# A change to a kernel

A Trainium2 kernel in raw Bass. Each change is traced through the code before it is run; then its result is given, and at the end why.

## The inputs

From the reference program:

~~~python
D_MODEL = 1024
BATCH = 1
SEQ = 256
DEPTH = 2
A_QK_DIM = 64
A_V_DIM = 2 * A_QK_DIM
A_WIDTH = D_MODEL // 2
A_HEADS = A_WIDTH // A_V_DIM
Q_BLOCK = 128
ROPE_THETA = 10000.0
POOL_WINDOWS = (2, 4, 8, 16)
B_WIDTH = D_MODEL // 2
POOL_GROUP = B_WIDTH // len(POOL_WINDOWS)
AB_IN = 3 * A_WIDTH + B_WIDTH
C_DIM = 128
C_HEADS = D_MODEL // C_DIM
C_IN = 4 * D_MODEL
CHUNK = 64
D_FF = ((8 * D_MODEL // 3 + 255) // 256) * 256
ALPHA = (2 * DEPTH) ** 0.25
BETA = (8 * DEPTH) ** -0.25
LN_EPS = 1e-5
N_AB = (DEPTH + 1) // 2
N_C = DEPTH // 2
kernel_name = "diffattn_pool_hgrn2_macaron_deepnorm"
_drawn_inputs = setup_inputs
def setup_inputs(seed: int = 0) -> dict:
    key = jax.random.key(seed)
    ks = jax.random.split(key, 20)
    def n(k, shape, s):
        return jax.random.normal(k, shape, jnp.float32) * s
    x = n(ks[0], (BATCH, SEQ, D_MODEL), 1.0)
    offsets = jax.random.randint(ks[1], (BATCH, 1), 0, 4096, dtype=jnp.int32)
    positions = offsets + jnp.arange(SEQ, dtype=jnp.int32)[None, :]
    return {
        "x": x,
        "positions": positions,
        "ln_gain": 1.0 + n(ks[2], (DEPTH, 3, D_MODEL), 0.05),
        "ln_bias": n(ks[3], (DEPTH, 3, D_MODEL), 0.02),
        "ffn1_w_in": n(ks[4], (DEPTH, D_MODEL, 2 * D_FF), D_MODEL ** -0.5),
        "ffn1_w_out": n(ks[5], (DEPTH, D_FF, D_MODEL), BETA * D_FF ** -0.5),
        "ffn2_w_in": n(ks[6], (DEPTH, D_MODEL, 2 * D_FF), D_MODEL ** -0.5),
        "ffn2_w_out": n(ks[7], (DEPTH, D_FF, D_MODEL), BETA * D_FF ** -0.5),
        "ab_w_in": n(ks[8], (N_AB, D_MODEL, AB_IN), D_MODEL ** -0.5),
        "ab_w_o": n(ks[9], (N_AB, A_WIDTH + B_WIDTH, D_MODEL), BETA * (A_WIDTH + B_WIDTH) ** -0.5),
        "diff_lambda": n(ks[10], (N_AB, 4, A_QK_DIM), 0.1),
        "diff_subln": 1.0 + n(ks[11], (N_AB, A_V_DIM), 0.05),
        "pool_w": n(ks[12], (N_AB, len(POOL_WINDOWS), POOL_GROUP, POOL_GROUP), POOL_GROUP ** -0.5),
        "pool_scale": 1.0 + n(ks[13], (N_AB, B_WIDTH), 0.1),
        "c_w_in": n(ks[14], (N_C, D_MODEL, C_IN), D_MODEL ** -0.5),
        "c_w_o": n(ks[15], (N_C, D_MODEL, D_MODEL), BETA * D_MODEL ** -0.5),
        "c_norm": 1.0 + n(ks[16], (N_C, C_DIM), 0.05),
        "hgrn_gamma": n(ks[17], (DEPTH, D_MODEL), 0.1),
    }
def setup_inputs(seed=0):
    import zlib
    import numpy as np
    out = dict(_drawn_inputs(seed))
    spreads = {}
    factors = {'diff_subln': 5.021, 'pool_scale': 2.676, 'c_norm': 5.266, 'hgrn_gamma': 8.0}
    for name, (base, spread) in spreads.items():
        noise = np.random.default_rng([zlib.crc32(name.encode()), seed]).standard_normal(out[name].shape)
        drawn = base * np.exp(spread * noise) if base else spread * noise
        out[name] = __import__('jax').numpy.asarray(drawn.astype(out[name].dtype))
    for name, factor in factors.items():
        out[name] = (out[name] * factor).astype(out[name].dtype)
    return out
~~~

## The kernel

This version passes the check below. Parts that the changes do not touch are left out, as marked.

~~~python
from contextlib import ExitStack
import concourse.bass as bass
from concourse import mybir
ALU = mybir.AluOpType
ACT = mybir.ActivationFunctionType
AX = mybir.AxisListType
F32 = mybir.dt.float32
F32R = mybir.dt.float32r
I32 = mybir.dt.int32
U8 = mybir.dt.uint8
P = 128
D = 1024
SEQ = 256
TT = SEQ // P
KB = D // P
# ... lines 16 to 23 left out
RAW = 3
RING = 6
# ... lines 26 to 32 left out
SM_SCALE = 64 ** -0.5
# ... lines 34 to 44 left out
def build(nc, x, positions, ln_gain, ln_bias, ffn1_w_in, ffn1_w_out, ffn2_w_in, ffn2_w_out, ab_w_in, ab_w_o,
          diff_lambda, diff_subln, pool_w, pool_scale, c_w_in, c_w_o, c_norm, hgrn_gamma, consts, out):
    with ExitStack() as ctx:
# ... lines 48 to 55 left out
        xT_hi = sb("xT_hi", [P, KB, SEQ], F32R)
# ... lines 57 to 60 left out
        ln_gb = sb("ln_gb", [P, 2, D])
# ... lines 62 to 78 left out
        ssq = sb("ssq", [P, 2, 8])
        kq_own = sb("kq_own", [P, 2, TT, 2])
        pos_i = sb("pos_i", [P, TT], I32)
        psum = ctx.enter_context(nc.psum_tensor("psum", [P, 8, 512], F32))
        bank = [psum[:, i] for i in (0, 1, 4, 5, 2, 3, 6, 7)]
        pair = [psum[:, 2 * i:2 * i + 2] for i in (0, 2, 1, 3)]
        Y = [bank[0:2], bank[2:4]]
        G = bank[4:6]
# ... lines 87 to 91 left out
        chunk_done = [sem(f"chunk_done{t}") for t in range(TT)]
        silu_ready, hid_ready, hidT_done, hidT_hi, hidT_lo = (
            sem("silu_ready"), sem("hid_ready"), sem("hidT_done"), sem("hidT_hi_ready"), sem("hidT_lo_ready"))
        y_done, var_ready, rstd_ready, x_ready = sem("y_done"), sem("var_ready"), sem("rstd_ready"), sem("x_ready")
# ... lines 96 to 98 left out
        S = {n: sem(n) for n in (
            "ab_tables_landed", "pool_tables_landed", "angles_ready", "sincos_ready", "lambda_products", "lambda_exps",
            "rope_done", "u_ready", "v_ready", "qkT_done", "qkT_ready",
            "scores_done", "maxima_ready", "probs_ready", "weights_ready", "weightsT_done", "weightsT_ready", "o_done",
# ... lines 103 to 118 stand in the diff
            if name in ORDER:
                phases[name] = at
                at += n
        N_UNITS = at
        AHEAD = 3
        FFN = {"F0": (0, ffn1_w_in, ffn1_w_out), "F1": (0, ffn2_w_in, ffn2_w_out),
# ... lines 125 to 130 left out
        CHUNKS_BEFORE, n = {}, 0
# ... lines 132 to 151 left out
        def region(a, *shape):
            n = 1
            for s in shape:
                n *= s
            v = arena[:, a:a + n]
            if len(shape) == 2:
                v = v.rearrange("p (a b) -> p a b", a=shape[0])
            if len(shape) == 3:
                v = v.rearrange("p (a b c) -> p a b c", a=shape[0], b=shape[1])
            return v
# ... lines 162 to 182 left out
        wts = [ln_gb[:, 0, 0:256].rearrange("p (h k) -> p h k", h=2),
               ln_gb[:, 0, 512:1024].rearrange("p (h k) -> p h k", h=2)]
        wT = [ln_gb[:, 1, 0:256].rearrange("p (h b f) -> p h b f", h=2, b=1),
              ln_gb[:, 1, 512:1024].rearrange("p (h b f) -> p h b f", h=2, b=2)]
        score = [pair[0][:, :, 0:2 * P].rearrange("p c (h k) -> p c h k", h=2),
                 pair[1].rearrange("p c (h k) -> p c h k", h=2)]
# ... lines 189 to 196 stand in the diff
        levels_both = psum[:, 4:8].rearrange("p (t b) f -> p t b f", b=2)
        state = region(6912, P)
        kq_tmp = region(8192, 2, P)
        klT = region(7040, P)
        o_hi_heads = region(7168, TT, 512)
        stage = region(4096, N_DECAY + NL, P)
        gam = region(1536, 2, D)
        lb_tmp = region(7168, D)
        o_half = [ffn_tok[:].rearrange("p a t f -> p (a t f)").rearrange("p (t f) -> p t f", t=TT), o_hi_heads]
        LV = [pair[1], pair[3]]
        Y_MIX = {"AB": [bank[4:6], bank[0:2]], "C": [bank[4:6], bank[2:4]]}
        @block.sync
        def _(sp):
            def load_gate_up(n, n_static, w, kh, c):
                load_halves(n, n_static, w, kh, 2, 0, c)
            def load_halves(n, n_static, w, kh, parts, g0, c):
                if not (type(n) is int and n < RAW):
                    sp.wait_ge(lo_ready, n - RAW + 1)
                dst = raw[:, n_static % RAW].rearrange("p (k g f) -> p k g f", k=4, g=2)
                src = w.rearrange("(k p) (g f) -> p k g f", p=P, g=parts)
                for g in range(2):
                    sp.dma_start(dst[:, :, g], src[:, 4 * kh:4 * kh + 4, g0 + g, bass.ds(c * FC, FC)]
                                 ).then_inc(raw_landed[n_static % RAW], 16)
# ... lines 220 to 224 left out
            for name in ORDER:
                s0 = phases[name]
                if name in FFN:
                    layer, w_in, w_out = FFN[name]
# ... lines 229 to 247 left out
                else:
                    w_in, w_out, order = ((ab_w_in[0], ab_w_o[0], AB_CHUNKS) if name == "AB"
                                          else (c_w_in[0], c_w_o[0], C_CHUNKS))
# ... lines 251 to 265 stand in the diff
                        load_rows(n, n, w_out, m)
            scaled = 4 * len(ORDER) - 4
            for t, parts in ((0, 2), (1, 4)):
                for cs in columns(parts):
                    scaled += 1
                    sp.wait_ge(x_ready, scaled)
# ... lines 272 to 274 left out
        def _(act):
            steps = [0]
            def step(ins):
                steps[0] += 1
                ins.then_inc(act_step, 1)
                act.wait_ge(act_step, steps[0])
            def split_hi(n, i=None):
                slot, use = n % RAW, n // RAW
                if n >= N_UNITS:
                    return
                if i is None:
                    act.wait_ge(raw_landed[slot], 32 * (use + 1))
                    if n >= RING:
                        used, value, _ = used_by[n - RING]
                        act.wait_ge(used, value)
                else:
                    used, value, per_iteration = used_by[n - RING]
                    act.wait_ge(raw_landed[slot], i * (32 * RING // RAW) + 32 * (use + 1))
                    act.wait_ge(used, i * per_iteration + value)
                nc.scalar.copy(w_hi[:, n % RING], raw[:, slot]).then_inc(hi_ready, 1)
            def xT_split(m, t):
                for h in range(2):
                    act.wait_ge(xT_done, 4 * m + 2 * t + h + 1)
                    nc.scalar.copy(xT_hi[:, 4 * h:4 * h + 4, t * P:(t + 1) * P],
                                   T[h].rearrange("p (k f) -> p k f", k=4)).then_inc(xT_hi_ready, 1)
            def ffn_silu(name, t, c, g):
                act.wait_ge(chunk_done[t], c + (CHUNKS_BEFORE[name] + 1))
                nc.scalar.activation(ffn_tok[:, 0, t], g[:, 0:FC], ACT.Silu).then_inc(silu_ready, 1)
# ... lines 303 to 351 left out
            def mix_ab(m):
# ... lines 353 to 362 left out
                for i in range(4):
                    act.wait_ge(S["qkT_done"], i + 1)
                    nc.scalar.activation((qT, kT)[i // 2][:, :, (i % 2) * P:(i % 2 + 1) * P],
                                         bank[i].rearrange("p (h f) -> p h f", h=4), ACT.Copy,
                                         scale=(SM_SCALE, 1.0)[i // 2]).then_inc(S["qkT_ready"], 1)
# ... lines 368 to 386 left out
                for g in range(4):
                    act.wait_ge(S["poolT_done"], g // 2 + 1)
                    nc.scalar.activation(xT_hi[:, 4 + g], bank[4 + g // 2][:, (g % 2) * SEQ:(g % 2 + 1) * SEQ],
                                         ACT.Copy, scale=cols[:, 2 + g:3 + g]).then_inc(S["poolT_hi"], 1)
# ... lines 391 to 396 left out
                for t in range(TT):
                    act.wait_ge(S["oT_done"], t + 1)
                    nc.scalar.activation(xT_hi[:, 0:4, t * P:(t + 1) * P],
                                         bank[2 + t].rearrange("p (h f) -> p h f", h=4),
                                         ACT.Copy, scale=cols[:, 0:1]).then_inc(S["oT_hi"], 1)
                split_hi(s0 + AHEAD + 11)
            def exps(it):
# ... lines 404 to 407 left out
                for c in range(2):
                    for h in range(2):
                        ins = nc.scalar.activation(probs[t][:, c, h], score[t][:, c, h], ACT.Exp,
                                                   bias=sm_max[:, t, c, h:h + 1],
                                                   accum_out=sm_sum[:, t, c, 2 * hp + h:2 * hp + h + 1])
                ins.then_inc(S["probs_ready"], 1)
            def u_copy(t):
                act.wait_ge(chunk_done[t], CHUNKS_BEFORE["AB"] + 4)
                nc.scalar.copy(u_tok[:, t], G[t]).then_inc(S["u_ready"], 1)
# ... lines 417 to 421 left out
            def squares(t):
                act.wait_ge(S["o_done"], t + 1)
                for h in range(HEADS_A):
                    col = 4 * t + h
                    ins = nc.scalar.activation(arena[:, 4096 + col * P:4096 + (col + 1) * P],
                                               T[t][:, h * P:(h + 1) * P], ACT.Square,
                                               accum_out=ssq[:, 0, col:col + 1])
# ... lines 429 to 493 stand in the diff
                step(nc.scalar.activation(logf, logf, ACT.Ln))
                if g >= 2:
                    act.wait_ge(S["exponents_done"], 4 * (g - 1))
                nc.scalar.copy(hT_hi[:, par].rearrange("p (t f) -> p t f", t=TT), logf).then_inc(S["logf_hi"], 1)
            def head_kqT(hd):
                act.wait_ge(S["kqT_done"], hd + 1)
                if hd >= 2:
# ... lines 501 to 513 stand in the diff
                act.wait_ge(S["state_done"], hd + 1)
                nc.scalar.copy(state, bank[0][:, 0:P]).then_inc(S["state_ready"], 1)
            def head_squares(hd):
                act.wait_ge(S["head_done"], hd + 1)
                for t in range(TT):
# ... lines 519 to 524 stand in the diff
                                     scale=cols[:, 1:2]).then_inc(S["headT_hi"], 1)
            act.dma_start(ident[:], consts[:, C_ID:C_ID + P]).then_inc(const_landed, 16)
            act.dma_start(x_tok[:, 0], x[0, 0:P]).then_inc(x_landed[0], 16)
            split_hi(0)
            xT_split(0, 0)
# ... lines 530 to 539 left out
        def _(dve):
            steps = [0]
            def step(ins):
                steps[0] += 1
                ins.then_inc(dve_step, 1)
                dve.wait_ge(dve_step, steps[0])
            def split_lo(n, i=None):
                if n >= N_UNITS:
                    return
                dve.wait_ge(hi_ready, n + 1 if i is None else i * RING + (n + 1))
                nc.vector.tensor_tensor(w_lo[:, n % RING], raw[:, n % RAW], w_hi[:, n % RING].bitcast(F32),
                                        ALU.subtract).then_inc(lo_ready, 1)
            def xT_split(m, t):
                for h in range(2):
                    dve.wait_ge(xT_hi_ready, 4 * m + 2 * t + h + 1)
                    dst = (slice(None), slice(4 * h, 4 * h + 4), slice(t * P, (t + 1) * P))
                    nc.vector.tensor_tensor(xT_lo[dst], T[h].rearrange("p (k f) -> p k f", k=4),
                                            xT_hi[dst].bitcast(F32), ALU.subtract).then_inc(xT_lo_ready, 1)
# ... lines 558 to 589 left out
            def norm(name, t):
                norm_stats(name, t)
                norm_gain(name, t)
                norm_scale(name, t)
# ... lines 594 to 769 left out
            def weights(it):
                hp, t = it // 2, it % 2
                hs = slice(2 * hp, 2 * hp + 2)
# ... lines 773 to 791 left out
            def lower_bound_args():
# ... lines 793 to 796 left out
                nc.vector.tensor_tensor(g1, g1, lb_tmp, ALU.subtract).then_inc(S["bound_args"], 1)
            def lower_bound(part):
# ... lines 799 to 801 left out
                step(nc.vector.tensor_tensor(total, g0, g1, ALU.add))
                step(nc.vector.reciprocal(total, total))
                nc.vector.tensor_tensor(g0, total, g0, ALU.mult)
                step(nc.vector.tensor_tensor(g1, total, g1, ALU.mult))
            def mix_c(m):
# ... lines 807 to 872 stand in the diff
                nc.vector.tensor_tensor(lo, logf, hi.bitcast(F32), ALU.subtract).then_inc(S["logf_lo"], 1)
            def head_factors(hd):
                dve.wait_ge(S["kqT_ready"], hd + 1)
                dve.wait_ge(S["decays_ready"], 2 * hd + 1)
# ... lines 877 to 879 left out
                for l, half in enumerate(LEVELS):
                    if l == 3:
                        dve.wait_ge(S["decays_ready"], 2 * hd + 2)
# ... lines 883 to 888 left out
            def head_scores(hd):
                if hd:
                    dve.wait_ge(S["head_done"], hd)
# ... lines 892 to 900 left out
                for l, t in order:
# ... lines 902 to 905 left out
                    ins = nc.vector.copy_predicated(scT[:, t], level_mask[:, l],
                                                    levels_both[:, t, l // 4, (l % 4) * P:(l % 4 + 1) * P])
                    if l < NL - 1:
                        steps[0] += 1
                        written[t] = steps[0]
# ... lines 911 to 926 stand in the diff
                src = xT_hi[:, 2 * p:2 * p + 2].rearrange("p h f -> p (h f)")
                nc.vector.scalar_tensor_tensor(out=dst, in0=bank[0], scalar=cols[:, 1:2], in1=src.bitcast(F32),
                                               op0=ALU.mult, op1=ALU.subtract).then_inc(S["headT_lo"], 1)
            split_lo(0)
# ... lines 931 to 941 left out
        def _(pool):
            steps = [0]
            def step(ins):
                steps[0] += 1
                ins.then_inc(pool_step, 1)
                pool.wait_ge(pool_step, steps[0])
            step(nc.gpsimd.memset(mhalf[:], -0.5))
            def load_gb(n):
                l, j = divmod(n, 3)
                for a, src in enumerate((ln_gain, ln_bias)):
                    pool.dma_start(ln_gb[:, a], src[l, j:j + 1].to_broadcast([P, D])).then_inc(gb_landed, 16)
            def norm(n):
                for t in range(TT):
                    pool.wait_ge(var_ready, 2 * n + t + 1)
                    nc.gpsimd.tensor_tensor(rstd[:, t:t + 1], veps[:, t:t + 1], mhalf[:, 0:1], ALU.pow
                                            ).then_inc(rstd_ready, 1)
# ... lines 958 to 1004 left out
        def _(pe):
# ... lines 1006 to 1113 left out
            def mix_ab(m):
# ... lines 1115 to 1145 left out
                def out_rows(t, i, ks=(0, 1), hs=(0, 1)):
                    j = OUT_UNITS["AB"][i]
                    ts = slice(t * P, (t + 1) * P)
                    rows(u0 + i, None, t, lambda k: xT_hi[:, 2 * j + k, ts], lambda k: xT_lo[:, 2 * j + k, ts],
                         i == 0, i == 3, t == TT - 1, Y_MIX["AB"], ks, hs)
# ... lines 1151 to 1214 left out
                out_rows(1, 3, hs=(0,))
                if m + 1 < len(ORDER):
                    xT(m + 1, 0)
                out_rows(1, 3, hs=(1,))
# ... lines 1219 to 1291 stand in the diff
            def head_kqT(hd):
# ... lines 1293 to 1301 stand in the diff
                for a, src in enumerate((k_tok, q_tok)):
                    for t in range(TT):
                        ins = nc.tensor.transpose(bank[0][:, (2 * a + t) * P:(2 * a + t + 1) * P], src[:, t, hs],
                                                  ident[:])
                ins.then_inc(S["kqT_done"], 1)
            def head_exponents(hd):
                g, hs = hd // 2, slice((hd % 2) * P, (hd % 2 + 1) * P)
                pe.wait_ge(S["logf_lo"], g + 1)
# ... lines 1310 to 1317 stand in the diff
                        nc.tensor.matmul(dst, hi[:, t, hs], rhs, start=True, stop=False)
# ... lines 1319 to 1325 stand in the diff
                        if (t, l) == (0, 3):
                            pe.wait_ge(S["factors_ready"], 2 * hd + 2)
                        ins = nc.tensor.matmul(LV[t][:, l // 4, (l % 4) * P:(l % 4 + 1) * P],
# ... lines 1329 to 1356 stand in the diff
                    for t in range(TT):
                        ins = nc.tensor.transpose(bank[0][:, (2 * h + t) * P:(2 * h + t + 1) * P],
                                                  o_half[hh // 4][:, t, (hh % 4) * P:(hh % 4 + 1) * P], ident[:])
                ins.then_inc(S["headT_done"], 1)
# ... lines 1361 to 1385 left out
    for half in LEVELS:
# ... lines 1387 to 1412 left out
~~~

## The check

Each version is built for the chip and then run in the instruction-level simulator with its race detector on. The run must end, and the outputs must be finite and agree with the reference within bounds. A version can fail by a data race, a semaphore race, a deadlock, NaN or inf, wrong values, a read of memory that it has not written, or a refusal by the build. The simulator fills memory that was never written with NaN and refuses most reads of bytes that still belong to an earlier tile.

## Change 1, to the kernel above

~~~diff
--- before.py
+++ after.py
@@ -103,16 +103,20 @@
             "eps_ready", "o_squares", "o_rms", "o_ready", "oT_done", "oT_hi", "oT_lo",
             "dT_done", "dT_ready", "poolT_done", "poolT_hi", "poolT_lo",
             "c_tables_landed", "gamma_landed", "bound_args", "bound_exps", "bound_ready",
-            "qf_sigmoids", "q_ready", "f_ready", "logf_hi", "logf_lo", "val_ready", "gate_sigmoid", "gate_ready",
+            "qf_sigmoids", "q_ready", "f_ready", "logf_hi", "logf_lo", "val_ready", "gate_ready",
             "kqT_done", "kqT_ready", "exponents_done", "decays_ready", "factors_ready",
             "levels_done", "head_scores_ready", "klT_done", "klT_ready", "state_done", "state_ready",
-            "head_done", "head_squares", "head_rms", "head_ready", "headT_done", "headT_hi", "headT_lo")}
+            "head_done", "head_squares", "head_rms", "head_ready", "head_gated", "headT_done", "headT_hi",
+            "headT_lo")}
         FFN_UNITS = 3 * NC
         AB_CHUNKS = (0, 1, 2, 3)
         OUT_UNITS = {"AB": (2, 3, 0, 1), "C": (0, 1, 2, 3)}
         GROUPS = 4
-        SLOTS = [((0, 0), (1, 0), (0, 1), (1, 1))] + [((0, 0), (0, 1), (1, 0), (1, 1))] * (GROUPS - 1)
-        C_CHUNKS = tuple((g, j) for g in range(GROUPS) for j in range(2))
+        C_CHUNKS = (("qf", 0), ("v", 0), ("qf", 1), ("qf", 2), ("v", 1), ("qf", 3), ("gate", 0), ("gate", 1))
+        C_COLUMN = {"v": 4, "gate": 6}
+        HALVES = range(8, 4 * len(C_CHUNKS))
+        KQT_AT = {9: 1, 13: 2, 14: 3, 17: 4, 20: 5, 25: 6, 26: 7}
+        GROUP_AT = {11: (1, 0), 12: (1, 1), 15: (2, 0), 17: (2, 1), 23: (3, 0), 24: (3, 1)}
         phases, at = {}, 0
         for name, n in (("F0", FFN_UNITS), ("AB", 2 * len(AB_CHUNKS) + 4), ("F1", FFN_UNITS), ("F2", FFN_UNITS),
                         ("C", 2 * len(C_CHUNKS) + 4), ("F3", FFN_UNITS)):
@@ -189,8 +193,8 @@
         qf = region(0, TT, 2, 256)
         q_tok, logf = qf[:, :, 0], qf[:, :, 1]
         k_tok = region(1024, TT, 256)
-        val = region(1536, 2, TT, 256)
-        gate = region(2560, 2, TT, 256)
+        val = [region(1536, TT, 512), region(2560, TT, 512)]
+        gate = [region(1536, TT, 512), region(0, TT, 512)]
         kqT = region(3584, 2, 4, P)
         fac = region(4608, NL + 1, TT, P)
         scT = region(6656, TT, P)
@@ -251,15 +255,16 @@
                     for j, c in enumerate(order):
                         for kh in range(2):
                             n = s0 + 2 * j + kh
-                            if name == "C":
-                                load_halves(n, n, w_in, kh, 4, 2 * c[1], c[0])
+                            if name == "C" and c[0] == "qf":
+                                load_halves(n, n, w_in, kh, 4, 0, c[1])
                                 continue
+                            first = (c if name == "AB" else C_COLUMN[c[0]] + c[1]) * 512
                             sp.wait_ge(lo_ready, n - RAW + 1)
                             for k in range(0, 4, 2):
                                 sp.dma_start(
                                     raw[:, n % RAW, k * 512:(k + 2) * 512].rearrange("p (k f) -> p k f", k=2),
                                     w_in.rearrange("(k p) f -> p k f", p=P)[:, 4 * kh + k:4 * kh + k + 2,
-                                                                            c * 512:(c + 1) * 512]
+                                                                            first:first + 512]
                                 ).then_inc(raw_landed[n % RAW], 16)
                     for i, m in enumerate(OUT_UNITS[name]):
                         n = s0 + 2 * len(order) + i
@@ -429,65 +434,81 @@
                 ins.then_inc(S["o_squares"], 1)
             def mix_c(m):
                 s0 = phases["C"]
-                k = CHUNKS_BEFORE["C"]
                 xT_split(m, 0)
-                for g in range(GROUPS):
-                    par = g % 2
-                    for slot, (j, t) in enumerate(SLOTS[g]):
-                        split_hi(s0 + AHEAD + 4 * g + slot)
-                        if g == 0 and slot == 0:
-                            xT_split(m, 1)
-                        if g == 0 and slot == 3:
-                            log_decay(g)
-                            head_kqT(0)
-                        act.wait_ge(chunk_done[t], k + 2 * g + j + 1)
-                        src = G[j] if g == 0 else G[t]
-                        if j == 0:
-                            if g:
-                                act.wait_ge(S["kqT_done"], 2 * g)
-                                act.wait_ge(S["logf_lo"], g)
-                            nc.scalar.activation(qf[:, t], src.rearrange("p (a f) -> p a f", a=2), ACT.Sigmoid
-                                                 ).then_inc(S["qf_sigmoids"], 1)
-                        else:
-                            if g == 0:
-                                act.wait_ge(S["bound_ready"], 1)
-                            if g >= 2:
-                                act.wait_ge(S["head_ready"], 4 * (g - 1))
-                            nc.scalar.copy(val[:, par, t], src[:, 0:256]).then_inc(S["val_ready"], 1)
-                            nc.scalar.activation(gate[:, par, t], src[:, 256:512], ACT.Sigmoid
-                                                 ).then_inc(S["gate_sigmoid"], 1)
-                        hd = (4 * g + slot - 3) // 2
-                        if hd < 0:
-                            continue
-                        if hd == 6:
+                split_hi(s0 + AHEAD)
+                xT_split(m, 1)
+                sigmoids(0, 0, G[0])
+                split_hi(s0 + AHEAD + 1)
+                act.wait_ge(S["bound_ready"], 1)
+                value(0, 0, G[1])
+                split_hi(s0 + AHEAD + 2)
+                sigmoids(0, 1, G[0])
+                split_hi(s0 + AHEAD + 3)
+                log_decay(0)
+                head_kqT(0)
+                for half in HALVES:
+                    hd, phase = divmod(half - HALVES[0], 3)
+                    t_ended = half // 2 % 2 ^ 1
+                    kind, c = C_CHUNKS[(half - 1) // 4]
+                    evacuates = half % 2 == 0
+                    early = kind == "v" or phase
+                    if half == 18:
+                        log_decay(2)
+                    if evacuates and kind == "qf" and phase == 1:
+                        sigmoids(c, t_ended, G[t_ended])
+                    if half % 2 == 0:
+                        split_hi(s0 + AHEAD + half // 2)
+                    if evacuates and early and not (kind == "qf" and phase == 1):
+                        evacuate(kind, c, t_ended)
+                    if half in KQT_AT:
+                        head_kqT(KQT_AT[half])
+                    if phase == 0:
+                        head_exp(hd)
+                        if evacuates and not early:
+                            evacuate(kind, c, t_ended)
+                        if hd:
+                            head_squares(hd - 1)
+                    elif phase == 1:
+                        if hd:
+                            head_norm(hd - 1)
+                    else:
+                        if hd == 7:
                             oT_split(0)
-                            head_squares(5)
-                            oT_split(1)
-                            head_exp(6)
-                            head_kqT(7)
-                        elif slot % 2:
-                            head_exp(hd)
-                            if hd:
-                                head_squares(hd - 1)
-                            if hd % 2 == 0:
-                                head_kqT(hd + 1)
-                        else:
-                            if hd % 2:
-                                head_kqT(hd + 1)
-                            head_state(hd)
-                            if slot == 2:
-                                log_decay(g)
+                        head_state(hd)
+                        if hd in (1, 5):
+                            log_decay(hd // 2 + 1)
+                evacuate("gate", 1, 1)
+                oT_split(1)
+                head_squares(7)
+                split_hi(s0 + AHEAD + 16)
+                head_norm(7)
                 oT_split(2)
-                head_state(6)
-                split_hi(s0 + AHEAD + 16)
                 split_hi(s0 + AHEAD + 17)
-                head_exp(7)
-                head_squares(6)
+                oT_split(3)
                 split_hi(s0 + AHEAD + 18)
-                head_state(7)
-                head_squares(7)
-                oT_split(3)
                 split_hi(s0 + AHEAD + 19)
+            def chunk_landed(i, t):
+                act.wait_ge(chunk_done[t], CHUNKS_BEFORE["C"] + i + 1)
+            def sigmoids(g, t, src):
+                chunk_landed(C_CHUNKS.index(("qf", g)), t)
+                if g:
+                    act.wait_ge(S["kqT_done"], 2 * g)
+                    act.wait_ge(S["logf_lo"], g)
+                nc.scalar.activation(qf[:, t], src.rearrange("p (a f) -> p a f", a=2), ACT.Sigmoid
+                                     ).then_inc(S["qf_sigmoids"], 1)
+            def value(v, t, src):
+                chunk_landed(C_CHUNKS.index(("v", v)), t)
+                nc.scalar.copy(val[v][:, t], src).then_inc(S["val_ready"], 1)
+            def gates(i, t, src):
+                chunk_landed(C_CHUNKS.index(("gate", i)), t)
+                if i == 0:
+                    act.wait_ge(S["head_done"], 4)
+                else:
+                    act.wait_ge(S["kqT_done"], 8)
+                    act.wait_ge(S["logf_lo"], GROUPS)
+                nc.scalar.activation(gate[i][:, t], src, ACT.Silu).then_inc(S["gate_ready"], 1)
+            def evacuate(kind, c, t):
+                {"qf": sigmoids, "v": value, "gate": gates}[kind](c, t, G[t])
             def log_decay(g):
                 par = g % 2
                 act.wait_ge(S["f_ready"], 2 * g + 2)
@@ -501,13 +522,16 @@
                     act.wait_ge(S["levels_done"], 2 * hd - 2)
                 nc.scalar.copy(kqT[:, hd % 2].rearrange("p a f -> p (a f)"), bank[0]).then_inc(S["kqT_ready"], 1)
             def head_exp(hd):
-                act.wait_ge(S["exponents_done"], 2 * hd + 2)
                 if hd:
                     act.wait_ge(S["head_done"], hd)
-                for b in range(2):
-                    nc.scalar.activation(fac[:, 4 * b:4 * b + 4].rearrange("p l t f -> p t l f"),
-                                         levels_both[:, :, b].rearrange("p t (l f) -> p t l f", l=4), ACT.Exp
-                                         ).then_inc(S["decays_ready"], 1)
+                act.wait_ge(S["exponents_done"], 2 * hd + 1)
+                for t in range(TT):
+                    ins = nc.scalar.activation(fac[:, 0:4, t], LV[t][:, 0].rearrange("p (l f) -> p l f", l=4), ACT.Exp)
+                ins.then_inc(S["decays_ready"], 1)
+                act.wait_ge(S["exponents_done"], 2 * hd + 2)
+                nc.scalar.activation(fac[:, 4:8].rearrange("p l t f -> p t l f"),
+                                     levels_both[:, :, 1].rearrange("p t (l f) -> p t l f", l=4), ACT.Exp
+                                     ).then_inc(S["decays_ready"], 1)
             def head_state(hd):
                 act.wait_ge(S["klT_done"], hd + 1)
                 nc.scalar.copy(klT, bank[0][:, 0:P]).then_inc(S["klT_ready"], 1)
@@ -519,6 +543,13 @@
                     col = 2 * (hd % 2) + t
                     nc.scalar.activation(bank[1][:, (2 + t) * P:(3 + t) * P], bank[1][:, t * P:(t + 1) * P],
                                          ACT.Square, accum_out=ssq[:, 0, col:col + 1]).then_inc(S["head_squares"], 1)
+            def head_norm(hd):
+                act.wait_ge(S["head_rms"], hd + 1)
+                for t in range(TT):
+                    col = 2 * (hd % 2) + t
+                    nc.scalar.activation(o_half[hd // 4][:, t, (hd % 4) * P:(hd % 4 + 1) * P],
+                                         bank[1][:, t * P:(t + 1) * P], ACT.Copy, scale=ssq[:, 1, col:col + 1]
+                                         ).then_inc(S["head_ready"], 1)
             def oT_split(p):
                 act.wait_ge(S["headT_done"], p + 1)
                 nc.scalar.activation(xT_hi[:, 2 * p:2 * p + 2].rearrange("p h f -> p (h f)"), bank[0], ACT.Copy,
@@ -807,66 +838,67 @@
                 s0 = phases["C"]
                 xT_split(m, 0)
                 norm(ORDER[m - 1], 1)
-                for g in range(GROUPS):
-                    par = g % 2
-                    for slot, (j, t) in enumerate(SLOTS[g]):
-                        if slot == 3 and g:
-                            logf_split(g)
-                        split_lo(s0 + AHEAD + 4 * g + slot)
-                        src = G[j] if g == 0 else G[t]
-                        if g == 0 and slot == 0:
-                            dve.wait_ge(x_ready, 4 * m)
-                            nc.vector.tensor_copy(ln_gb[:], gam).then_inc(S["bound_ready"], 1)
-                            xT_split(m, 1)
-                            dve.wait_ge(S["bound_ready"], 1)
-                        if slot == 3 and g == 0:
-                            logf_split(g)
-                        if j == 0:
-                            gs = slice(g * 256, (g + 1) * 256)
-                            rest, lb, f = ln_gb[:, 0, gs], ln_gb[:, 1, gs], logf[:, t]
-                            dve.wait_ge(S["qf_sigmoids"], 2 * g + t + 1)
-                            nc.vector.tensor_tensor(q_tok[:, t], q_tok[:, t], src[:, 0:256], ALU.mult
-                                                    ).then_inc(S["q_ready"], 1)
-                            step(nc.vector.tensor_tensor(f, f, rest, ALU.mult))
-                            step(nc.vector.tensor_tensor(k_tok[:, t], rest, f, ALU.subtract))
-                            nc.vector.scalar_tensor_tensor(out=f, in0=f, scalar=1e-18, in1=lb,
-                                                           op0=ALU.max, op1=ALU.add).then_inc(S["f_ready"], 1)
-                            for h in range(2):
-                                hs = slice(h * P, (h + 1) * P)
-                                ins = nc.vector.tensor_tensor_reduce(
-                                    out=kq_tmp[:, h], in0=k_tok[:, t, hs], in1=q_tok[:, t, hs], scale=1.0, scalar=0.0,
-                                    op0=ALU.mult, op1=ALU.add, accum_out=kq_own[:, par, t, h:h + 1])
-                            step(ins)
-                        else:
-                            dve.wait_ge(S["gate_sigmoid"], 2 * g + t + 1)
-                            nc.vector.tensor_tensor(gate[:, par, t], gate[:, par, t], src[:, 256:512], ALU.mult
-                                                    ).then_inc(S["gate_ready"], 1)
-                        hd = (4 * g + slot - 3) // 2
-                        if hd < 0:
-                            continue
+                split_lo(s0 + AHEAD)
+                dve.wait_ge(x_ready, 4 * m)
+                nc.vector.tensor_copy(ln_gb[:], gam).then_inc(S["bound_ready"], 1)
+                xT_split(m, 1)
+                dve.wait_ge(S["bound_ready"], 1)
+                queries_decays(0, 0, G[0])
+                split_lo(s0 + AHEAD + 1)
+                split_lo(s0 + AHEAD + 2)
+                queries_decays(0, 1, G[0])
+                split_lo(s0 + AHEAD + 3)
+                logf_split(0)
+                for half in HALVES:
+                    hd, phase = divmod(half - HALVES[0], 3)
+                    if half % 2 == 0:
+                        split_lo(s0 + AHEAD + half // 2)
+                    if half in GROUP_AT:
+                        g, t = GROUP_AT[half]
+                        queries_decays(g, t, G[t])
+                    if half == 18:
+                        logf_split(2)
+                    if phase == 0:
+                        if hd == 7:
+                            head_gate(0, 1, 0, 4)
+                        head_factors(hd)
+                    elif phase == 1:
                         if hd == 6:
+                            head_gate(0, 0, 0, 4)
+                    else:
+                        if hd == 7:
                             oT_split(0)
-                            head_out(5)
-                            oT_split(1)
-                            head_factors(6)
-                        elif slot % 2:
-                            head_factors(hd)
-                            if hd:
-                                head_out(hd - 1)
-                        else:
-                            head_scores(hd)
+                        head_scores(hd)
+                        if hd in (1, 5):
+                            logf_split(hd // 2 + 1)
+                head_gate(1, 0, 0, 2)
+                oT_split(1)
+                head_gate(1, 1, 0, 2)
                 oT_split(2)
-                head_scores(6)
+                head_gate(1, 0, 2, 4)
+                head_gate(1, 1, 2, 4)
                 split_lo(s0 + AHEAD + 16)
+                oT_split(3)
                 split_lo(s0 + AHEAD + 17)
-                head_factors(7)
-                head_out(6)
-                head_scores(7)
+                norm("C", 0)
                 split_lo(s0 + AHEAD + 18)
-                head_out(7)
-                oT_split(3)
                 split_lo(s0 + AHEAD + 19)
-                norm("C", 0)
+            def queries_decays(g, t, src):
+                gs = slice(g * 256, (g + 1) * 256)
+                rest, lb, f = ln_gb[:, 0, gs], ln_gb[:, 1, gs], logf[:, t]
+                dve.wait_ge(S["qf_sigmoids"], 2 * g + t + 1)
+                nc.vector.tensor_tensor(q_tok[:, t], q_tok[:, t], src[:, 0:256], ALU.mult
+                                        ).then_inc(S["q_ready"], 1)
+                step(nc.vector.tensor_tensor(f, f, rest, ALU.mult))
+                step(nc.vector.tensor_tensor(k_tok[:, t], rest, f, ALU.subtract))
+                nc.vector.scalar_tensor_tensor(out=f, in0=f, scalar=1e-18, in1=lb,
+                                               op0=ALU.max, op1=ALU.add).then_inc(S["f_ready"], 1)
+                for h in range(2):
+                    hs = slice(h * P, (h + 1) * P)
+                    ins = nc.vector.tensor_tensor_reduce(
+                        out=kq_tmp[:, h], in0=k_tok[:, t, hs], in1=q_tok[:, t, hs], scale=1.0, scalar=0.0,
+                        op0=ALU.mult, op1=ALU.add, accum_out=kq_own[:, g % 2, t, h:h + 1])
+                step(ins)
             def logf_split(g):
                 hi, lo = (a[:, g % 2].rearrange("p (t f) -> p t f", t=TT) for a in (hT_hi, hT_lo))
                 dve.wait_ge(S["logf_hi"], g + 1)
@@ -911,16 +943,12 @@
                         ins.then_inc(dve_step, 1)
                     else:
                         ins.then_inc(S["head_scores_ready"], 1)
-            def head_out(hd):
-                g = hd // 2
-                dve.wait_ge(S["head_rms"], hd + 1)
-                dve.wait_ge(S["gate_ready"], 2 * g + 2)
-                for t in range(TT):
-                    col = 2 * (hd % 2) + t
-                    nc.vector.scalar_tensor_tensor(
-                        out=o_half[hd // 4][:, t, (hd % 4) * P:(hd % 4 + 1) * P], in0=bank[1][:, t * P:(t + 1) * P],
-                        scalar=ssq[:, 1, col:col + 1], in1=gate[:, g % 2, t, (hd % 2) * P:(hd % 2 + 1) * P],
-                        op0=ALU.mult, op1=ALU.mult).then_inc(S["head_ready"], 1)
+            def head_gate(i, t, h0, h1):
+                dve.wait_ge(S["gate_ready"], 2 * i + t + 1)
+                dve.wait_ge(S["head_ready"], 2 * (4 * i + h1 - 1) + t + 1)
+                o, hs = o_half[i], slice(h0 * P, h1 * P)
+                nc.vector.tensor_tensor(o[:, t, hs], o[:, t, hs], gate[i][:, t, hs], ALU.mult
+                                        ).then_inc(S["head_gated"], 1)
             def oT_split(p):
                 dve.wait_ge(S["headT_hi"], p + 1)
                 dst = xT_lo[:, 2 * p:2 * p + 2].rearrange("p h f -> p (h f)")
@@ -1219,73 +1247,60 @@
             def mix_c(m):
                 s0 = phases["C"]
                 first_chunks(m, s0)
-                for g in range(GROUPS):
-                    for slot, (j, t) in enumerate(SLOTS[g]):
-                        if g == 0:
-                            if t == 0:
-                                continue
-                            if j == 0:
-                                pe.wait_ge(S["q_ready"], 1)
-                                pe.wait_ge(S["qf_sigmoids"], 1)
-                                project(s0, None, 1, G[0])
-                            else:
-                                pe.wait_ge(S["gate_ready"], 1)
-                                project(s0 + 2, None, 1, G[1], FIRST)
-                                head_kqT(0)
-                                project(s0 + 2, None, 1, G[1], SECOND)
-                        else:
-                            if g == 1 and j == 0 and t == 0:
-                                pe.wait_ge(S["q_ready"], 2)
-                                pe.wait_ge(S["qf_sigmoids"], 2)
-                            elif j == 0:
-                                pe.wait_ge(S["gate_ready"], 2 * (g - 1) + t + 1)
-                            else:
-                                pe.wait_ge(S["q_ready"], 2 * g + t + 1)
-                                pe.wait_ge(S["qf_sigmoids"], 2 * g + t + 1)
-                            project(s0 + 2 * (2 * g + j), None, t, G[t])
-                        hd = (4 * g + slot - 3) // 2
-                        if hd < 0:
-                            continue
-                        if hd == 6:
+                pe.wait_ge(S["q_ready"], 1)
+                pe.wait_ge(S["qf_sigmoids"], 1)
+                project(s0, None, 1, G[0])
+                pe.wait_ge(S["val_ready"], 1)
+                project(s0 + 2, None, 1, G[1], FIRST)
+                head_kqT(0)
+                project(s0 + 2, None, 1, G[1], SECOND)
+                for half in HALVES:
+                    hd, phase = divmod(half - HALVES[0], 3)
+                    c, t = half // 4, half // 2 % 2
+                    if half in KQT_AT:
+                        head_kqT(KQT_AT[half])
+                    if phase == 0:
+                        if hd:
+                            head_outputs(hd - 1)
+                        head_exponents(hd)
+                    elif phase == 2:
+                        if hd == 7:
                             head_oT(0)
-                            head_outputs(5)
-                            head_exponents(6)
-                        elif slot % 2:
-                            if hd:
-                                head_outputs(hd - 1)
-                            head_exponents(hd)
-                            if hd % 2 == 0:
-                                head_kqT(hd + 1)
-                        else:
-                            if hd % 2:
-                                head_kqT(hd + 1)
-                            head_levels(hd)
+                        head_levels(hd)
+                    if half % 2 == 0:
+                        bank_read(c, t)
+                    project(s0 + 2 * c, None, t, G[t], (FIRST, SECOND)[half % 2])
                 u0 = s0 + 2 * len(C_CHUNKS)
+                head_outputs(7)
                 head_oT(1)
                 out_rows(u0, 0, 0)
-                head_kqT(7)
+                head_oT(2)
                 out_rows(u0, 0, 1)
-                head_oT(2)
-                head_levels(6)
+                head_oT(3)
                 out_rows(u0, 0, 2)
-                head_outputs(6)
-                head_exponents(7)
-                head_levels(7)
-                head_outputs(7)
-                out_rows(u0, 1, 0)
-                out_rows(u0, 1, 1, (0,))
-                head_oT(3)
-                out_rows(u0, 1, 1, (1,))
                 out_rows(u0, 0, 3)
-                out_rows(u0, 1, 2)
+                for j in range(3):
+                    out_rows(u0, 1, j)
                 out_rows(u0, 1, 3, hs=(0,))
                 if m + 1 < len(ORDER):
                     xT(m + 1, 0)
                 out_rows(u0, 1, 3, hs=(1,))
+            def bank_read(c, t):
+                if c == 2:
+                    kind, i, t_before = (("qf", 0, 1), ("v", 0, 1))[t]
+                else:
+                    (kind, i), t_before = C_CHUNKS[c - 1], t
+                if kind == "qf":
+                    pe.wait_ge(S["q_ready"], 2 * i + t_before + 1)
+                    pe.wait_ge(S["qf_sigmoids"], 2 * i + t_before + 1)
+                elif kind == "v":
+                    pe.wait_ge(S["val_ready"], 2 * i + t_before + 1)
+                else:
+                    pe.wait_ge(S["gate_ready"], 2 * i + t_before + 1)
             def out_rows(u0, t, j, ks=(0, 1), hs=(0, 1)):
                 pe.wait_ge(S["headT_lo"], j + 1)
                 if t == 0 and j == 0:
-                    pe.wait_ge(S["gate_ready"], 2 * GROUPS)
+                    pe.wait_ge(S["gate_ready"], 4)
                 ts = slice(t * P, (t + 1) * P)
                 rows(u0 + j, None, t, lambda k: xT_hi[:, 2 * j + k, ts], lambda k: xT_lo[:, 2 * j + k, ts],
                      j == 0, j == 3, t == TT - 1, Y_MIX["C"], ks, hs)
@@ -1293,9 +1308,7 @@
                 g, hs = hd // 2, slice((hd % 2) * P, (hd % 2 + 1) * P)
                 pe.wait_ge(S["q_ready"], 2 * g + 2)
                 pe.wait_ge(S["f_ready"], 2 * g + 2)
-                if hd == 7:
-                    pe.wait_ge(S["headT_lo"], 2)
-                elif hd >= 2:
+                if hd >= 2:
                     pe.wait_ge(S["state_ready"], hd - 1)
                 elif hd == 1:
                     pe.wait_ge(S["kqT_ready"], 1)
@@ -1310,8 +1323,8 @@
                 if hd:
                     pe.wait_ge(S["head_scores_ready"], 2 * hd)
                 hi, lo = (h[:, g % 2].rearrange("p (t f) -> p t f", t=TT) for h in (hT_hi, hT_lo))
-                for t in range(TT):
-                    for b, d0, d1 in (((0, 0, 4), (1, 4, 8)) if t == 0 else ((0, 8, 9), (0, 1, 4), (1, 4, 8))):
+                for b, parts in ((0, ((0, 0, 4), (1, 8, 9), (1, 1, 4))), (1, ((0, 4, 8), (1, 4, 8)))):
+                    for t, d0, d1 in parts:
                         c0 = P if (d0, d1) == (1, 4) else 0
                         dst = LV[t][:, b, c0:c0 + (d1 - d0) * P]
                         rhs = decay[:, d0:d1].rearrange("p l f -> p (l f)")
@@ -1319,7 +1332,7 @@
                         ins = nc.tensor.matmul(dst, lo[:, t, hs], rhs, start=False, stop=True)
                     ins.then_inc(S["exponents_done"], 1)
             def head_levels(hd):
-                g, hs = hd // 2, slice((hd % 2) * P, (hd % 2 + 1) * P)
+                hs = slice((hd % 4) * P, (hd % 4 + 1) * P)
                 pe.wait_ge(S["factors_ready"], 2 * hd + 1)
                 for t in range(TT):
                     for l in range(NL):
@@ -1329,28 +1342,31 @@
                                                fac[:, 1 + l, t], fac[:, 1 + l, t], start=True, stop=True)
                     ins.then_inc(S["levels_done"], 1)
                     if t == 0:
-                        last_read, count = {6: (S["headT_lo"], 3), 7: (S["state_ready"], 7)}.get(
-                            hd, (S["kqT_ready"], hd + 2))
-                        pe.wait_ge(last_read, count)
+                        if hd == 7:
+                            pe.wait_ge(S["headT_lo"], 1)
+                        else:
+                            pe.wait_ge(S["kqT_ready"], hd + 2)
                         nc.tensor.transpose(bank[0][:, 0:P], fac[:, 0, 0], ident[:]).then_inc(S["klT_done"], 1)
                 pe.wait_ge(S["klT_ready"], hd + 1)
-                pe.wait_ge(S["val_ready"], 2 * g + 2)
-                nc.tensor.matmul(bank[0][:, 0:P], klT, val[:, g % 2, 0, hs], start=True, stop=True
+                pe.wait_ge(S["val_ready"], 2 * (hd // 4) + 1)
+                nc.tensor.matmul(bank[0][:, 0:P], klT, val[hd // 4][:, 0, hs], start=True, stop=True
                                  ).then_inc(S["state_done"], 1)
             def head_outputs(hd):
-                g, hs = hd // 2, slice((hd % 2) * P, (hd % 2 + 1) * P)
+                hs = slice((hd % 4) * P, (hd % 4 + 1) * P)
                 pe.wait_ge(S["state_ready"], hd + 1)
                 pe.wait_ge(S["head_scores_ready"], 2 * hd + 2)
                 if hd:
                     pe.wait_ge(S["head_ready"], 2 * hd)
-                nc.tensor.matmul(bank[1][:, 0:P], scT[:, 0], val[:, g % 2, 0, hs], start=True, stop=True)
-                nc.tensor.matmul(bank[1][:, P:2 * P], scT[:, 1], val[:, g % 2, 1, hs], start=True, stop=False)
+                pe.wait_ge(S["val_ready"], 2 * (hd // 4) + 2)
+                v = val[hd // 4]
+                nc.tensor.matmul(bank[1][:, 0:P], scT[:, 0], v[:, 0, hs], start=True, stop=True)
+                nc.tensor.matmul(bank[1][:, P:2 * P], scT[:, 1], v[:, 1, hs], start=True, stop=False)
                 nc.tensor.matmul(bank[1][:, P:2 * P], fac[:, 0, 1], state, start=False, stop=True
                                  ).then_inc(S["head_done"], 1)
             def head_oT(p):
-                pe.wait_ge(S["head_ready"], 4 * p + 4)
-                last_read, count = ((S["state_ready"], 6), (S["headT_lo"], 1), (S["kqT_ready"], 8),
-                                    (S["state_ready"], 8))[p]
+                pe.wait_ge(S["head_gated"], (2, 2, 4, 6)[p])
+                last_read, count = ((S["state_ready"], 7), (S["state_ready"], 8), (S["headT_lo"], 2),
+                                    (S["headT_lo"], 3))[p]
                 pe.wait_ge(last_read, count)
                 for h in range(2):
                     hh = 2 * p + h
~~~

### Trace

1. The diff, hunk by hunk.
 - Semaphores: `gate_sigmoid` goes, `head_gated` arrives.
 - Constants: `SLOTS` goes; `C_CHUNKS` is now qf0, v0, qf1, qf2, v1, qf3, gate0, gate1; `HALVES` = 8..31; `KQT_AT` and `GROUP_AT` are new.
 - Regions: `val` is [1536..2560), [2560..3584); `gate` is [1536..2560), [0..1024).
 - SP: the column of each chunk load.
 - ACT: `mix_c` is rewritten; `head_exp` is split in two; `head_norm` is new.
 - DVE: `mix_c` is rewritten; `head_out` becomes `head_gate`.
 - PE: `mix_c`, `head_kqT`, `head_exponents`, `head_levels`, `head_outputs` and `head_oT` change.

2. Loads. For v0 the columns are (4+0)*512 = 2048..2560, v1 2560..3072, gate 3072..4096. The qf load takes `load_halves(...,4,0,c)` with g=0,1, hence column blocks 0 and 1024 at offset c*FC. Both forms make two DMAs of 16 per unit, 32 in all, matching `32 * (use + 1)`. Closed.

3. Split counts. ACT calls splits AHEAD+0..3, then half//2 = 4..15 on even halves, then 16..19. DVE does 0..3, 4..15, 16..19. Both are in ascending order and 20 = 2*8+4. `hi_ready` counting holds.

4. Does `val`/`gate` overlap lose data? `gate[0]` overwrites `val[0]` after `head_done` >= 4. `head_outputs(3)`, the fourth, is the last read of `val[0]`; `head_levels(3)` reads it earlier. `gate[1]` takes [0,1024), which is `qf`. It waits `kqT_done` 8 (q_tok of group 3 transposed) and `logf_lo` 4. DVE's tensor_tensor_reduce reads of q_tok precede `logf_split(3)` on DVE with `step(ins)`. Ordered. Is k_tok, at 1024..1536, left alone by the gate writes? Yes. `gam` at 1536..3584 is read by `tensor_copy(ln_gb, gam)`, then `bound_ready`; ACT waits that before `value(0,0)`. `o_half[1]` is 7168..8192, while `lb_tmp` lies there earlier. Closed.

5. PE order by half (PE): projections c=half//4, t=half//2%2. Phase cycles: half 8 hd0 ph0; 9 ph1; 10 ph2; 11 hd1 ph0; ... 29 hd7 ph0; 30 ph1; 31 ph2. KQT: 9→1, 13→2, 14→3, 17→4, 20→5, 25→6, 26→7.

6. Deadlock run, first trips. PE half 8: `head_exponents(0)` needs `logf_lo` 1. ACT `log_decay(0)` waits `f_ready` 2, DVE supplies it in `queries_decays(0,1)`; fine. `bank_read(2,0)` waits q_ready 1; passes. ACT before half 8 waited chunk 0 t1 and `value(0,0)`; these were issued earlier on PE. ACT `head_kqT(0)` precedes HALVES and needs kqT_done 1, issued by PE after the first halves of chunk 1 t1. Closed.
 ACT half 8: t_ended = 4%2^1 = 1, kind = C_CHUNKS[7//4=1] = v0. The bank ended at half 8 is chunk 1, t1: `evacuate("v",0,1)` waits chunk_done[1] for i=1; reads G[1]. PE projects chunk 2 t0 into G[0], whose prior content was qf0 t1, read by q_ready; but `bank_read(2,0)` returns (qf,0,1): q_ready 2, qf_sigmoids 2. Correct. For t=1 it waits ("v",0,1): val_ready 2. Correct too.

7. Does `value` at half 8 happen before `head_exp(0)`? `early` is true for v, so yes, and no dependency cycle arises.
 Half 10: ended chunk (9//4=2) qf1, t=5%2^1 = 0. Phase 2, so early: `evacuate` then `sigmoids(1,0)` waits kqT_done 2 and logf_lo 1. PE half 9 issued `head_kqT(1)`, which needs `kqT_ready` 1. PE then `head_levels(0)` at half 10 waits kqT_ready 2; ACT half 9 does `head_kqT(1)`. Closed. DVE `GROUP_AT` 11→(1,0): after `head_scores(0)` at half 10. Those need PE levels(0), needing factors_ready from DVE half 8 and kqT_ready 2 from ACT; PE then waits klT_ready 1 from ACT `head_state(0)` at half 10 after sigmoids(1,0), which needs chunk 2 t0 done on PE at half 9. Fine.
 Half 12: chunk (11//4=2) t=6%2^1 = 1: `sigmoids(1,1)`, hd1 phase 1; the phase==1 branch runs it. DVE 12→(1,1). PE half 12 `bank_read(3,0)`: qf1 t0: q_ready 3, DVE half 11. Good.

8. ACT half 12 phase 1, then `head_norm(0)` after `head_rms` 1, from Pool in left-out lines. `head_squares(0)` ran at half 11 after `head_exp(1)`, which waits `head_done` 1, from PE half 11 `head_outputs(0)`, which needs `head_scores_ready` 2 (DVE half 10) and state_ready 1. Pool's loop presumably counts head_squares; its lines are left out, and the formerly passing counts are unchanged.

9. Half 14 (hd 2, ph 0): ended chunk 13//4=3 qf2, t=7%2^1 = 0. Not early: `head_kqT(3)`, `head_exp(2)`, then `sigmoids(2,0)` needing kqT_done 4, logf_lo 2. KQT 13→2 and 14→3 on PE: kqT(3) waits state_ready 2. ACT half 13 `head_state(1)` then log_decay(1): needs f_ready 4, DVE half 12. DVE half 13 logf_split(1). PE half 13: `head_kqT(2)` waits state_ready 1, then levels(1) waits kqT_ready 3; ACT half 13 `head_kqT(2)` precedes head_state(1). Closed. Is q_ready for kqT(2) 2g+2 = 4? Yes, DVE half 12.
 `log_decay(1)`'s Ln reads logf in qf while sigmoids(2,0) waits logf_lo 2. Good.

10. Half 15: DVE (2,0); waits qf_sigmoids 5, ACT half 14. Half 16 (hd2 ph2): ACT chunk 15//4=3, t=0^1 = 1: sigmoids(2,1), early; it waits chunk_done of chunk 3 t1, PE half 15, whose `bank_read(3,1)` at half 14 waits q_ready 4. PE half 16: levels(2), kqT_ready 4 from ACT 14, `bank_read(4,0)` = qf2 t0: q_ready 5. DVE 17→(2,1). PE half 17: kqT(4) waits q_ready 6, f_ready 6 and state_ready 3 (ACT half 16). DVE half 17 phase 0 executes GROUP_AT before `head_factors(3)`. ACT half 17: `head_kqT(4)`, then head_exp(3). PE half 17 kqT(4) waits before exponents(3). DVE's (2,1) needs only ACT half 16. Closed.
 Half 18: ACT `log_decay(2)` first: f_ready 6, fine; `exponents_done` >= 4*(g-1)=4 when heads 0,1 are done. Good. DVE half 18 logf_split(2). Evacuate at 18: (17//4=4) v1 t=9%2^1 = 0.
 `val[1]` at 2560..3584 has no predecessor beyond gam. Half 20: v1 t1, kqT(5).

11. Is the kqT buffer parity safe? kqT(4) at ACT waits levels_done 2*4-2 = 6, i.e. heads 0..2, both halves; parity user is head 2. PE issued levels(2) at half 16. kqT(5): levels_done 8, levels(3) at PE half 19; fine. But DVE's head_factors reads kqT too; levels depend on factors, as before. kqT(3) needs levels_done 4; PE levels(1) at 13. kqT(6) at 25: levels_done 10 = levels(4) at 22. kqT(7) at 26: 12, levels(5) at 25, PE issues that at 25. PE half 25 order: kqT(6), which waits state_ready 5 (ACT 22), then levels(5), waiting kqT_ready 7 from ACT kqT(6), at ACT half 25. Closed. Half 26: kqT(7) waits state_ready 6, ACT half 25.

12. Bank[0] between kqT and klT: PE kqT(5) at half 20 overwrites bank[0] after state_ready 4: state(3) at ACT half 19. levels(4) transposes after kqT_ready 6. kqT(1) at half 9 waits kqT_ready 1. Good.

13. Group 3: chunk 5 projected halves 20..23. ACT half 22 (hd4 ph2): 21//4=5, t=11%2^1 = 0: sigmoids(3,0) waits kqT_done 6 (PE half 20), logf_lo 3 (DVE 18). DVE 23→(3,0). ACT half 24 (hd5 ph1): t=1: sigmoids(3,1), DVE 24. PE bank_read(6,0) at half 24: q_ready 7. kqT(6) needs q_ready 8 at 25; ok. log_decay(3) at half 25 after head_state(5): exponents_done 8. logf_split(3) DVE 25. The hT parity of group 3 overwrites group 1: DVE lo write follows hi. Exponents(3) done; the wait covers it.
 kq_own parity: (2,0) at half 15 overwrites group 0 with head 1's scores issued at DVE half 13; (3,0) at 23 follows scores(3) at half 19. Same DVE; completion order rests on left-out scores lines, but later scores use `written` waits and a `step` in the queries delays.

14. Gates. ACT half 26 (hd6 ph0): kind = 25//4=6 gate0, t=13%2^1 = 0; early false: kqT(7), head_exp(6), then gates(0,0): head_done 4 long met. Half 28: gate0 t1. Half 30: 29//4=7 gate1 t0: waits kqT_done 8 (PE 26), logf_lo 4. After loop gate1 t1. PE bank_read(7,0) at 28: gate0 t0 gate_ready 1; at 30: gate_ready 2. Good.
 DVE half 27 (hd6 ph1): head_gate(0,0): gate_ready 1, head_ready 7. head_norm(3) at ACT half 21 (hd4 ph1). Half 29: head_gate(0,1): gate_ready 2 (ACT 28), head_ready 8. Good.
 The read-after-write on `o_half` is across engines with semaphores.

15. Late heads. PE half 31: head_oT(0) waits head_gated 2, state_ready 7 (ACT head_state(6) half 28). ACT half 31: oT_split(0), head_state(7). PE levels(7) waits headT_lo 1: DVE oT_split(0) at half 31 before scores(7). Good. oT_split(0) writes xT_hi[:,0:2] while projection of chunk 7 still reads xT_hi!
 Half 31's PE `project(...t=1, SECOND)` is issued after head_oT(0), and half 30's FIRST before it. ACT writes xT_hi[:, 0:2] once headT_done 1, while PE's SECOND reads xT_hi tokens for kh=1, i.e. k 4..7 if SECOND is the second K half.

16. Which k does SECOND read? FIRST and SECOND are defined in left-out lines. The loads use 4*kh+k, so FIRST plausibly means kh=0, k=0..3, and its matmuls are issued before head_oT(0)'s transposes; PE matmuls complete in order per the Trainium skill (TensorE page), so `headT_done` implies those reads finished. oT_split(0) touches k 0,1. oT_split(1), k 2,3, follows the half 30 FIRST too. oT_split(2), k 4,5: head_oT(2) is issued after all projections. The placement agrees with that reading: this closes on the names.

17. After the loop. head_outputs(7) waits head_ready 14: head_norm(6) at ACT half 30 (hd7 ph1), squares(6) at 29. head_oT(1): head_gated 2, state_ready 8. head_oT(2): head_gated 4, headT_lo 2. DVE: head_gate(1,0,0,2) waits gate_ready 3, head_ready 2*5+0+1 = 11; (1,1,0,2) gate_ready 4, head_ready 12. These are heads 4,5, fine. DVE oT_split(1) needs headT_hi 2: ACT oT_split(1) after evacuating gate1. head_gated: 3 after first, 4 after (1,1,0,2). DVE then oT_split(2). PE `out_rows(0,0)` sits between, writing Y_MIX["C"][0] = bank[4:6] = G after gate_ready 4. It waits headT_lo 1 and w units s0+16: the lo split of AHEAD+16 = s0+19 is later; needed s0+16 is AHEAD+13, done at half 26.
 out_rows(0,1) for unit 17, headT_lo 2; out_rows(0,2) unit 18, headT_lo 3, lo split AHEAD+15 at half 30. Unit 19 is AHEAD+16: DVE splits it after head_gate(1,*,2,4), needing head_ready 15 and 16. head_norm(7) on ACT follows split_hi(AHEAD+16): that needs the ring slot n-6 = s0+13 used, and raw landing; fine. ACT then oT_split(2) needs headT_done 3: PE head_oT(2) after out_rows(0,0). DVE oT_split(2) precedes head_gate(1,0,2,4); no cycle, as ACT head_norm(7) precedes oT_split(2).
 PE head_oT(3) waits head_gated 6, headT_lo 3; DVE gives these before split_lo(16). ACT split_hi(17) = s0+20 waits ring n-6 = s0+14, chunk 7 kh0, used. ACT oT_split(3) next; DVE oT_split(3) after split_lo(16). Then split_hi(18)= s0+21, reuse of s0+15. split_hi(19)= s0+22 needs s0+16 used by out_rows(1,0). That comes after out_rows(0,3) on PE, needing headT_lo 4. DVE norm("C",0) waits y_done for t=0 after out_rows(0,3), unit 19 ready. Closed. SP raw loads need lo_ready n-2; s0+22's load needs lo_ready s0+20, fine.

18. The bank[1] squares scratch: head_squares writes bank[1] columns 2P.. while head_outputs for the next head waits head_ready 2*hd; ACT's head_norm is in order after. ACT reads bank[1] at its end. Bank sharing with DVE is now gone from there. ssq parity: head_squares(hd) overwrites ssq[:,0] after head_rms(hd-2); earlier head_norm waits it. Does ssq[:,1] have Pool overwriting while head_norm(hd-2) reads? squares(hd) waits head_done(hd), itself waiting head_ready. Closed.

19. head_exp now starts after exponents_done 2hd+1, reading bank index 0 of LV while PE writes bank index 1: distinct banks. LV[1] gets both (8,9) to c0=0 and (1,4) to c0=P..4P. `fac` is written in two parts with decays_ready +1 each; DVE waits 2hd+1, then at l==3 2hd+2: fac index 1+l = 4. fac[0..3] covers l 0..2. Matches. The first increment sits on t=1 only; ACT is FIFO, yet the earlier t=0 write is unwaited; the Trainium skill calls the ScalarE queue strict FIFO, and the increment fires on the later instruction's completion. In the same way `exps` increments on its last activation.
 The first exponent increment covers four matmul pairs including t=0; PE completes in order.
 PE head_exponents(hd) overwriting levels banks waits head_scores_ready 2hd. Good.

20. Gate math: Silu on G equals z*sigmoid(z) and Silu is used already in FFN. Norm-scaled output times gate gives the old product. The state uses `val[hd // 4]` at t=0 and waits val_ready 1 or 3; counts run v0 t0,t1,v1 t0,t1. head 4 levels at half 22 needs val_ready 3 (ACT 18). Good.

21. Forecast: no closed step leaves a fault. The riskiest new access is `oT_split(0)` writing xT_hi under the last projection, held by the placement of `FIRST` before `head_oT(0)`; the left-out Pool and scores lines add residual doubt. A pass is the expected outcome.

Verdict before the run: it passes the check (chance of passing: 77 in 100).

### Result

The version passed the check. It also gave the right result on a Trainium2 chip.

## Why change 1 passed

A near version failed with a data race:

~~~text
RaceCondition: Single-core race (core 0)
WRITE(xT_hi) without proper synchronization with prior op READ(xT_hi) which is PE instruction #3563, but this WRITE is only synchronized with PE instructions through #3561.
Prior Instruction I-5927 :  PE Matmult out=[dt.float32@psum_set+1536:[[4096, 128], [1, 512]]] in=[dt.float32r@w_lo_set+10240:[[12288, 128], [1, 512]], dt.float32r@xT_hi_set+128:[[2048, 128], [1, 128]]] start_tensor_calc=False stop_tensor_calc=False tile_size=(128, 128) tile_position=(0, 0) 
[cut]
~~~

From that version to this one (the hunks that bear on the fault; 4 others are left out):

~~~diff
--- before.py
+++ after.py
@@ -472,13 +472,12 @@
                         if hd:
                             head_norm(hd - 1)
+                    else:
                         if hd == 7:
                             oT_split(0)
-                    else:
-                        if hd == 7:
-                            oT_split(1)
                         head_state(hd)
                         if hd in (1, 5):
                             log_decay(hd // 2 + 1)
                 evacuate("gate", 1, 1)
+                oT_split(1)
                 head_squares(7)
                 split_hi(s0 + AHEAD + 16)
@@ -864,17 +866,16 @@
                         if hd == 6:
                             head_gate(0, 0, 0, 4)
+                    else:
                         if hd == 7:
                             oT_split(0)
-                    else:
-                        if hd == 7:
-                            oT_split(1)
                         head_scores(hd)
                         if hd in (1, 5):
                             logf_split(hd // 2 + 1)
                 head_gate(1, 0, 0, 2)
+                oT_split(1)
                 head_gate(1, 1, 0, 2)
+                oT_split(2)
                 head_gate(1, 0, 2, 4)
                 head_gate(1, 1, 2, 4)
-                oT_split(2)
                 split_lo(s0 + AHEAD + 16)
                 oT_split(3)
@@ -1263,10 +1264,7 @@
                             head_outputs(hd - 1)
                         head_exponents(hd)
-                    elif phase == 1:
+                    elif phase == 2:
                         if hd == 7:
                             head_oT(0)
-                    else:
-                        if hd == 7:
-                            head_oT(1)
                         head_levels(hd)
                     if half % 2 == 0:
~~~

The easiest place to break is `xT_hi`: `oT_split` rewrites k-blocks that the last C chunk still reads. `oT_split(0)` waits only `headT_done`, which PE raises in `head_oT(0)`.

In the near version `head_oT(0)` stood in `phase == 1`. For `hd == 7` that is half 30, before that half's `project(..., FIRST)` was issued. The message matches: the READ takes `xT_hi_set+128`, which is k 0, tokens 128 to 255, into `psum_set+1536`, which is `G[1]`. Its `w_lo` slot 5 fits chunk 7's first unit: 111 + 14 = 125, and 125 % 6 = 5. The WRITE was ordered only through PE #3561, while the READ is #3563. The part of the message shown does not name the writing instruction; in the printed code the next write of k 0 after that read is ACT's `oT_split(0)`.

Now `elif phase == 2:` holds `head_oT(0)`, at half 31, after FIRST. The Trainium skill's TensorE page says matmuls complete in program order, so `headT_done` at 1 covers those reads. `head_oT(1)` to `head_oT(3)` follow the whole loop. SECOND at half 31 is still issued after `head_oT(0)`, so it must not read k 0 or 1. Its definition is left out; the clean run agrees.

The trace in hindsight. The forecast was right. Steps 15 and 16 decided it: FIRST stands before `head_oT(0)`.

Step 19 is false in "covers four matmul pairs": `((0, 0, 4), (1, 8, 9), (1, 1, 4))` gives three pairs before the first increment. Its conclusion stands. Step 6 is false in "`bank_read(2,0)` waits q_ready 1": the `c == 2` branch gives `("qf", 0, 1)`, so it waits for 2, as the same step says further on; DVE's `queries_decays(0, 1)` supplies it, so no deadlock follows.

Step 16 rested on a guess, "closes on the names", since `FIRST` and `SECOND` are left out. The near run shows a chunk read of k 0 after `head_oT(0)` moved ahead of FIRST, and the clean run settles that SECOND does not race with `oT_split(0)`. Step 8 rested on Pool's left-out loop and step 13 on left-out scores lines; the pass leaves no fault there in the simulator. The chip's right result is reported separately.

To carry over. When a schedule change lets a later phase overwrite an operand buffer, place the producing matmul or transpose whose semaphore releases the write against each PE read still to be issued, k-block by k-block.
